# A change to a kernel

A Trainium2 kernel in raw Bass. Each change is traced through the code before it is run; then its result is given, and at the end why.

## The inputs

From the reference program:

~~~python
D_MODEL = 1024
BATCH = 1
SEQ = 1024
DEPTH = 1
PLE_DIM = 256
D_POOL = D_MODEL // 2
POOL_WINDOWS = (2, 4, 8, 16)
N_POOL_GROUPS = len(POOL_WINDOWS)
POOL_GROUP_DIM = D_POOL // N_POOL_GROUPS
SB_HEADS = 8
SB_HEAD_DIM = 64
D_SB = SB_HEADS * SB_HEAD_DIM
Q_BLOCK = 128
D_FF = ((8 * D_MODEL // 3 + 255) // 256) * 256
D_IN = D_POOL + 3 * D_SB + 2 * D_MODEL
RMS_EPS = 1e-6
ML_H = 4
ML_HD = D_MODEL // 8
ML_W = ML_H * ML_HD
ML_CONV = 4
ML_CHUNK = 64
ATT_H = 8
ATT_KV = 2
ATT_HD = 64
ATT_W = ATT_H * ATT_HD
WINDOW = 128
ATT_BLOCK = WINDOW
ROPE_THETA = 10000.0
MIX_W = ML_W + ATT_W
IN_COLS = 4 * ML_W + 2 * ML_H + ATT_W + 2 * ATT_KV * ATT_HD
D_FF_2 = 2816
FFN_CONV = 3
N_MOD = 6
_drawn_inputs = setup_inputs
def setup_inputs(seed=0):
    out = dict(first_inputs(seed))
    for name, value in second_inputs(seed + 1).items():
        if name != "x":
            out[name + "_2"] = value
    return out
def setup_inputs(seed=0):
    import zlib
    import numpy as np
    out = dict(_drawn_inputs(seed))
    spreads = {}
    factors = {'norm_mix': 4.479,
     'pool_scale': 6.354,
     'norm_ffn': 4.471,
     'norm_ple': 200.0,
     'norm_final': 2.759,
     'pre_mix_g_2': 3.991,
     'ml_conv_b_2': 64.0,
     'ml_i_b_2': 200.0,
     'ml_norm_g_2': 24.983,
     'attn_sinks_2': 51.912,
     'attn_norm_g_2': 15.416,
     'post_mix_g_2': 10.343,
     'pre_ffn_g_2': 2.919,
     'ffn_conv_b_2': 7.697,
     'post_ffn_g_2': 11.192}
    for name, (base, spread) in spreads.items():
        noise = np.random.default_rng([zlib.crc32(name.encode()), seed]).standard_normal(out[name].shape)
        drawn = base * np.exp(spread * noise) if base else spread * noise
        out[name] = __import__('jax').numpy.asarray(drawn.astype(out[name].dtype))
    for name, factor in factors.items():
        out[name] = (out[name] * factor).astype(out[name].dtype)
    return out
~~~

## The kernel

This version passes the check below. Parts that the changes do not touch are left out, as marked.

~~~python
from contextlib import ExitStack
import numpy as np
import concourse.bass as bass
from concourse import mybir
F32 = mybir.dt.float32
F32R = mybir.dt.float32r
BF16 = mybir.dt.bfloat16
ACT = mybir.ActivationFunctionType
ALU = mybir.AluOpType
AX = mybir.AxisListType
P = 128
T = 1024
D = 1024
KD = D // P
NB = T // P
HALF = 512
# ... lines 17 to 20 left out
D_SB = 512
# ... lines 22 to 24 left out
ML_H, ML_D = 4, 128
ML_CONV = 4
# ... lines 27 to 32 left out
def _columns():
    at = 0
    for name, n in (
        ("norm_mix", KD), ("norm_ffn", KD), ("norm_ple", KD), ("norm_final", KD), ("pool_scale", 4),
        ("pre_mix_g", KD), ("ml_conv_w", ML_CONV * 8), ("ml_conv_b", 8), ("gate_b", 1), ("ml_norm_g", ML_H),
# ... lines 38 to 58 left out
    half = AT_DIM // 2
# ... lines 60 to 75 left out
SHARED = {name: place for place, names in {
# ... lines 77 to 81 left out
    "y_scaled": ("y_first", "y_scaled2"),
    "gate_sig": ("c_silu", "emb", "pg_sig", "silu", "g_sig", "gelu"),
    "vg_out": ("vg_raw",),
# ... lines 85 to 91 stand in the diff
    "modulation": ("ada", "mod", "gain"),
    "gating_v": ("gate", "gate_scaled", "up", "pg", "pg_emb", "g_a", "g_b"),
    "ml_small": ("ml_ss_scaled", "ml_scale", "ml_den"),
    "at_small": ("o_den", "row_max", "at_max", "sink", "neg_max", "prob_t", "o_tok", "o_normed", "o_out"),
# ... lines 96 to 102 stand in the diff
class Signals:
    def __init__(self, nc, stack, known):
        self.nc, self.stack, self.known = nc, stack, known
# ... lines 106 to 113 left out
    def of(self, name, key, by=1):
        place, sem = self.sem(name)
        self.value[place] += by
        assert (name, key) not in self.at, (name, key)
        self.at[name, key] = self.value[place]
        return sem, by
class Await:
    def __init__(self, signals, engine):
        self.signals, self.engine, self.past = signals, engine, {}
    def wait_ge(self, name, key):
        place, sem = self.signals.sem(name)
        known = self.signals.known
        value = known[name, key] if known else 1
        if self.past.get(place, 0) < value:
            self.past[place] = value
            self.engine.wait_ge(sem, value)
    def own(self, name):
        place, sem = self.signals.sem(name)
        value = self.signals.value[place]
        if self.past.get(place, 0) < value:
            self.past[place] = value
            self.engine.wait_ge(sem, value)
class Pairs:
    def __init__(self, mem):
        self.mem, self.n, self.place, self.emptied = mem, 0, {}, [()] * 4
    def take(self, use, emptied):
# ... lines 140 to 142 left out
        before, self.emptied[i] = self.emptied[i], emptied
        return before
    def begin(self, n, emptied):
        self.n, self.emptied = n, list(emptied)
# ... lines 147 to 197 left out
        for g, par, before in ((1, 0, False), (1, 0, True), (1, 1, False), (1, 1, True), (0, 0, False), (0, 1, False)):
# ... lines 199 to 201 left out
CHUNKS = mixing_chunks()
PER_PAIR = len(CHUNKS) // 4
# ... lines 204 to 206 left out
    return max(i for i, (j, par, g, before, _, first, _) in enumerate(CHUNKS) if fits(j, par, g, first // 4))
def quad_where(fits):
    return max(q for q, (j, par, g, _) in enumerate(QUADS) if fits(j, par, g))
# ... lines 210 to 212 left out
def two_blocks(nc, io, known=None):
    with ExitStack() as ctx:
        S = Signals(nc, ctx, known)
# ... lines 216 to 234 left out
        psum = ctx.enter_context(nc.psum_tensor("psum_mem", [P, 8, HALF], F32))
        pairs = Pairs(psum)
        first = ExitStack()
# ... lines 238 to 288 left out
        CP = ML_CONV - 1
        ml = ExitStack()
        v_ml = sb_in(ml, "v_ml", [P, NB, ML_H, W1])
        qk = sb_in(ml, "qk_ml", [P, 2 * ML_H, CP + T])
        q_ml = [qk[:, h, CP:] for h in range(ML_H)]
        k_ml = [qk[:, ML_H + h, CP:] for h in range(ML_H)]
# ... lines 295 to 318 left out
        o_out = [sb_in(at, f"o_out{i}", [P, 4, P]) for i in range(2)]
# ... lines 320 to 322 left out
        sig_o = [sb_in(ml, f"sig_o{i}", [P, T]) for i in range(ML_H)]
# ... lines 324 to 326 left out
        k_tok = [sb_in(ml, f"k_tok{i}", [P, ML_H, P]) for i in range(2)]
        v_weighted = [sb_in(ml, f"v_weighted{i}", [P, ML_H, W1]) for i in range(2)]
        num = [sb_in(ml, f"num{i}", [P, ML_H, W1]) for i in range(2)]
        num_sq = sb_in(ml, "num_sq", [P, ML_H, P])
        h_norm = [sb_in(ml, f"h_norm{i}", [P, ML_H, P]) for i in range(2)]
        ml_small = [sb_in(ml, f"ml_small{i}", [P, 4, ML_H]) for i in range(2)]
        ml.close()
        GATES = 16
        BESIDE = (GATES,) + tuple(range(16))
# ... lines 336 to 341 stand in the diff
        y = sb_in(ys, "y_mem", [P, KD, T])
        with ExitStack() as xs:
# ... lines 344 to 356 left out
        def vec(name, i=0, n=1):
            return vecs[:, VEC[name] + i:VEC[name] + i + n]
# ... lines 359 to 362 left out
        def block_of(b):
            return slice(b * P, (b + 1) * P)
        def bank(b):
            return psum[:, b, :]
        carried = {i for i, (_, _, g, before, _, _, _) in enumerate(CHUNKS) if g == 1 and not before}
# ... lines 368 to 371 left out
        at_end = {
            "first": [("inv", ("a", 1, "square")), ("inv_v", ("a", 1)), ("sum", ("a", 1)), ("row_v", ("a", 5))],
            "attn": [("y", len(SUMS) - 1), ("weight_lo", LAST), ("mixed", len(QUADS) - 1)],
        }
        def tensor(e):
# ... lines 377 to 385 left out
            def project(use, n, rhs, emptied, blocks=range(KD)):
                for event in pairs.take(use, emptied):
                    w.wait_ge(*event)
                i = n % 2
                for at, b in enumerate(blocks):
                    high, low = w_hi[:, i, block_of(b)], w_lo[:, i, block_of(b)]
# ... lines 392 to 415 left out
            def sum_partitions(stage, row, emptied):
# ... lines 417 to 419 left out
                for half in range(NH):
                    e.matmul(pairs.half(use, half), const("ones"), row[:, half_of(half)], start=True, stop=True,
                             skip_group_check=True).then_inc(*S.of("sum", (stage, half)))
            def turn(out, in_, rows=P):
                ident = consts[0:rows, CONST["ident"]:CONST["ident"] + rows]
                return e.transpose(out, in_, ident)
# ... lines 426 to 463 left out
            def score(i):
                j, par, g, before, n, first, blocks = CHUNKS[i]
# ... lines 466 to 515 left out
            for i in range(len(CHUNKS) + MIX_AFTER + 4):
                j, step = divmod(i, PER_PAIR)
# ... lines 518 to 620 left out
            for event in pairs.take(use, (("v_at", 0),)):
                w.wait_ge(*event)
            w.wait_ge("v_at_raw", 0)
# ... lines 624 to 629 stand in the diff
                for s in BESIDE:
                    n = take("w_gates" if s == GATES else "w_ml")
# ... lines 632 to 643 stand in the diff
                        w.wait_ge("w_hi", n)
                        for k in (k0, k0 + 1):
                            high, low, cols = w_hi[:, i, block_of(k)], w_lo[:, i, block_of(k)], half_of(half)
# ... lines 647 to 651 left out
                            made = e.matmul(bank(6 + half), low, h_hi[:, k, cols], start=False, stop=k == KD - 1,
                                            skip_group_check=True)
# ... lines 654 to 660 stand in the diff
            def attend_scores(n, g):
                first = P if n == 0 else 0
                k0, width = (n - 1) * P + first, 2 * P - first
# ... lines 664 to 668 left out
                for i in range(HG // 2):
                    cols = slice(i * 2 * P, i * 2 * P + width)
                    for b in range(2):
# ... lines 672 to 674 left out
                        e.matmul(bank(b)[:, cols], q_at[h // 2][rows, block_of(n)], k_both[g][rows, k0:k0 + width],
                                 start=True, stop=False, skip_group_check=True)
                    for b in range(2):
                        made = e.matmul(bank(b)[:, cols], ident_bf[:, :], band_bf[:, first:2 * P], start=False, stop=True,
# ... lines 679 to 681 left out
            def attend_mix(n, g, filler):
                first = P if n == 0 else 0
                k0, width = (n - 1) * P + first, 2 * P - first
                kbs = range(width // P)
                for hp in range(HG // 2):
# ... lines 687 to 692 left out
                    for hh in range(2):
                        w.wait_ge("prob", (n, g, 2 * hp + hh))
                        for kb in kbs:
                            made = turn(bank(b)[:, hh * 2 * P + kb * P:hh * 2 * P + (kb + 1) * P],
                                        prob[g][2 * hp + hh][:, block_of(kb)])
# ... lines 698 to 703 left out
                    for hh in range(2):
                        h = g * HG + 2 * hp + hh
                        for kb in kbs:
                            vb = (k0 // P + kb) * P + g * AT_DIM
                            made = e.matmul(bank(4)[:, h * AT_DIM:(h + 1) * AT_DIM],
                                            prob_t[hp][:, hh * 2 * P + kb * P:hh * 2 * P + (kb + 1) * P],
                                            v_at[:, vb:vb + AT_DIM], start=kb == 0, stop=kb == kbs[-1],
# ... lines 711 to 718 stand in the diff
                made.then_inc(*S.of("o_turned", n))
            filler = beside_steps()
# ... lines 721 to 726 left out
            for at_step, (n, g) in enumerate(steps):
# ... lines 728 to 736 left out
            for _ in range(STEPS_BETWEEN // 2):
# ... lines 738 to 742 left out
            for i, row in enumerate((3, 6, 1, 0)):
# ... lines 744 to 746 left out
            for _ in range(STEPS_BETWEEN // 2):
                next(filler)
            def four(name, c, first_bank, lhs, rhs):
                for h in range(ML_H):
                    made = e.matmul(bank(first_bank + h // 2)[:, (h % 2) * W1:(h % 2 + 1) * W1], lhs(h), rhs(h),
                                    start=True, stop=True, skip_group_check=True)
# ... lines 753 to 759 stand in the diff
                else:
                    w.wait_ge("prob", (NB - 1, 1, 2))
                for h in range(ML_H):
                    w.wait_ge("qk_ml", h)
                    w.wait_ge("qk_ml", 4 + h)
                    made = e.matmul(bank(0)[:, block_of(h)], k_ml[h][:, block_of(c)], q_ml[h][:, block_of(c)],
# ... lines 766 to 772 stand in the diff
                    w.wait_ge("o_out", NB - 1)
                for h in range(ML_H):
                    made = turn(bank(5)[:, block_of(h)], k_ml[h][:, block_of(c)])
                made.then_inc(*S.of("k_turned", c))
            def chunk_sums(c):
# ... lines 778 to 786 left out
                four("inter", c, 1, lambda h: q_ml[h][:, block_of(c)], lambda h: state[:, h, :])
                w.wait_ge("k_tok", c)
                w.wait_ge("v_weighted", c)
                four("next", c, 3, lambda h: k_tok[c % 2][:, h, :], lambda h: v_weighted[c % 2][:, h, :])
# ... lines 791 to 794 left out
                for s in range(8, 12):
                    for half in range(NH):
                        w.wait_ge("vg_out", (s, half))
                w.wait_ge("inter_out", (c, ML_H - 1))
                four("intra", c, 1, lambda h: p_tile[c % 2][:, h, :], lambda h: v_ml[:, c, h, :])
            def chunk_out(c):
# ... lines 801 to 807 stand in the diff
                made.then_inc(*S.of("h_turned", c))
            order = (4, 5, 6, 7, 0, 1, 2, 3)
# ... lines 810 to 821 left out
            pairs.begin(231, [(("p_tile", 7), ("num", (7, 0))), (("num", (7, 1)), ("state", (7, 1))),
                              (("state", (7, 3)), ("h_gated", (7, 3))), (("vg_out", (15, 1)),)])
# ... lines 824 to 837 left out
            use = ("sum", "mid")
# ... lines 839 to 842 left out
            for k in range(KD):
                w.wait_ge("square", ("mid", k))
                for half in range(NH):
                    e.matmul(pairs.half(use, half), const("ones"), tmp[:, (k + 1) % 2, half_of(half)], start=k == 0,
                             stop=k == KD - 1, skip_group_check=True).then_inc(*S.of("sum", ("mid", k, half)))
# ... lines 848 to 863 left out
        def scalar(e):
            w = Await(S, e)
            taken, done = [0], [0]
            def ahead(n):
                while done[0] < min(taken[0] + n, len(units)):
# ... lines 869 to 874 left out
                    e.copy(w_hi[:, i, 0:width], w_raw[:, i, 0:width]).then_inc(*S.of("w_hi", c))
# ... lines 876 to 880 left out
            def square(stage, k, out, in_, scale=1.0):
                e.activation(out, in_, ACT.Square, bias=0.0, scale=scale).then_inc(*S.of("square", (stage, k)))
            def inverse(stage, row, t, sums=None, eps=0):
                logarithms()
                for half in range(NH):
                    cols = half_of(half)
                    r = row[:, cols]
                    w.wait_ge("sum", (stage, half) if sums is None else (stage, sums, half))
                    e.activation(r, pairs.half(("sum", stage), half), ACT.Ln, bias=eps_col[:, eps:eps + 1],
                                 scale=1.0 / D).then_inc(*S.of("inv", (stage, half, "ln")))
                    w.own("inv")
                    e.activation(r, r, ACT.Exp, bias=0.0, scale=-0.5).then_inc(*S.of("inv", (stage, half, "exp")))
                    w.own("inv")
                    e.activation(t[:, cols], r, ACT.Square, bias=0.0,
                                 scale=(0.5 / D) ** 0.5).then_inc(*S.of("inv", (stage, half, "square")))
# ... lines 896 to 898 left out
            for k in range(KD):
                w.wait_ge(f"in_x{k}", "first")
                e.activation(h_hi[:, k, :], x_first[:, k, :], ACT.Copy, bias=0.0,
                             scale=vec("norm_mix", k)).then_inc(*S.of("h_hi", ("a", k)))
# ... lines 903 to 913 left out
            def cut_q(j, half, par):
# ... lines 915 to 918 left out
                e.copy(q_both[par][rows, cols], tmp[rows, 0, cols]).then_inc(*S.of("q_hi", (j, half, par)))
            def cut_k(j, half, par):
# ... lines 921 to 924 left out
                e.copy(k_twice[par][rows, cols], tmp[rows, 1, cols]).then_inc(*S.of("k_hi", (j, half, par)))
# ... lines 926 to 950 left out
            for i in range(len(CHUNKS) + MIX_AFTER + 5):
                j, step = divmod(i, PER_PAIR)
# ... lines 953 to 956 left out
                if i < len(CHUNKS):
# ... lines 958 to 962 left out
                    e.activation(fail[i % 2][:, HALF - width:HALF], z, ACT.Sigmoid, bias=0.0,
                                 scale=-1.0).then_inc(*S.of("fail", i))
                    if i >= 4:
                        w.wait_ge("weight_turned", i - 4)
                    e.activation(beta[i % 4][:, 0:width], z, ACT.Sigmoid, bias=0.0,
                                 scale=1.0).then_inc(*S.of("beta", i))
# ... lines 969 to 978 left out
                if i in carried:
                    n, first = CHUNKS[i][4], HALF - CHUNKS[i][6] * P
# ... lines 981 to 1019 left out
            for m in range(KD):
# ... lines 1021 to 1024 left out
                for b, name in enumerate(("g_a", "g_b")):
                    w.wait_ge(name, m)
                    g = tmp[:, b, :]
                    e.activation(g, g, ACT.Sigmoid, bias=0.0, scale=1.0).then_inc(*S.of("g_sig", (m, b)))
# ... lines 1029 to 1041 left out
            for k in range(KD):
# ... lines 1043 to 1045 left out
                e.activation(h_hi[:, k, :], x1[:, k, :], ACT.Copy, bias=0.0,
                             scale=vec("norm_ffn", k)).then_inc(*S.of("h_hi", ("ffn", k)))
            e.activation(c_silu[:, :], vec("c", 0, KD), ACT.Silu, bias=0.0, scale=1.0).then_inc(*S.of("c_silu", 0))
            for g in range(N_GROUPS + 1):
                if g < N_GROUPS:
                    for i in range(g * FFN_GROUP, (g + 1) * FFN_GROUP):
# ... lines 1052 to 1060 left out
                        e.activation(s, s, ACT.Silu, bias=0.0, scale=1.0).then_inc(*S.of("silu", i))
                        if i > 0:
                            unit()
                        if i >= KF - 2:
                            k = i - (KF - 2)
                            w.wait_ge("in_p", k)
                            e.copy(p_hi[:, k, :], tmp[:, 1, :]).then_inc(*S.of("p_hi", k))
# ... lines 1068 to 1070 left out
                        e.copy(hid_hi_a[g % 2][:, i % FFN_GROUP, :], s).then_inc(*S.of("hid_hi", ("a", i)))
                if g > 0:
                    for half in range(2):
                        unit()
                        if g == N_GROUPS:
                            for m in range(4 * half, 4 * half + 4):
                                w.wait_ge("x1", (g - 1, m))
                                w.wait_ge("full", ("up", KF - 1))
                                e.activation(h_hi[:, m, :], x1[:, m, :], ACT.Copy, bias=0.0,
                                             scale=vec("norm_ple", m)).then_inc(*S.of("h_hi", ("ple", m)))
# ... lines 1081 to 1090 left out
            for m in range(KD):
                if m % 4 == 0:
                    unit()
                    for mi in range(4):
# ... lines 1095 to 1097 left out
                        e.copy(emb[mi][:, :], pairs.whole(("pp", m + mi))).then_inc(*S.of("emb", m + mi))
# ... lines 1099 to 1105 left out
                e.activation(s, s, ACT.Sigmoid, bias=0.0, scale=1.0).then_inc(*S.of("pg_sig", m))
# ... lines 1107 to 1110 left out
                square("next", m, row2[:, :] if m == 0 else tmp[:, (at + 2) % 2, :], x1[:, m, :],
                       scale=vec("norm_final", m))
# ... lines 1113 to 1115 left out
            for k in range(KD):
                w.wait_ge("normed", ("mix2", k))
                w.wait_ge("full", ("pg", KD - 1))
                e.activation(h_hi[:, k, :], tmp[:, k % 2, :], ACT.Identity, bias=mod[:, k:k + 1],
                             scale=1.0).then_inc(*S.of("h_hi", ("mix2", k)))
            taken[0] += 2
            ahead(1)
            for k in range(KD):
                w.wait_ge(f"parked{k}", "first")
            w.wait_ge("row_parked", 0)
            w.wait_ge("h_lo", ("mix2", KD - 1))
            def rope_in_of(s):
# ... lines 1128 to 1130 left out
                e.copy(rope_in[s % 2][:, :], pairs.whole(("qk_at", s))).then_inc(*S.of("rope_in", s))
# ... lines 1132 to 1139 left out
            e.copy(tmp[:, 1, :], pairs.whole(("v_at", 0))).then_inc(*S.of("v_at_raw", 0))
            w.wait_ge("full", ("v_at", "turned"))
            e.copy(v_at[:, :], pairs.whole(("v_at", "turned"))).then_inc(*S.of("v_at", 0))
            w.wait_ge("k_both", (AT_KV - 1, 1))
            w.wait_ge("rope_cos", 4)
            def gate_steps():
                f = slice(32, 36)
                w.wait_ge("gate_v", "min")
                e.activation(gate_e[f, :], gate_e[f, :], ACT.Exp, bias=0.0, scale=1.0).then_inc(*S.of("gate_a", "exp"))
                w.own("gate_a")
                e.activation(gate_e[f, :], gate_e[f, :], ACT.Ln, bias=1.0, scale=1.0).then_inc(*S.of("gate_a", "ln"))
# ... lines 1151 to 1156 left out
                e.activation(wt, m, ACT.Exp, bias=m_old, scale=-1.0).then_inc(*S.of("gate_a", "w"))
                w.wait_ge("gate_v", "nf")
                e.activation(nf, nf, ACT.Exp, bias=0.0, scale=-1.0).then_inc(*S.of("gate_a", "nf"))
                w.wait_ge("gate_v", "shift")
                e.activation(i_, g, ACT.Exp, bias=shift_c, scale=1.0).then_inc(*S.of("gate_a", "ws"))
                e.activation(dec, shift_c, ACT.Exp, bias=m_old, scale=1.0).then_inc(*S.of("gate_a", "decay"))
                yield
            gating = gate_steps()
            def beside_out(s, half):
                b, cols = bank(6 + half), half_of(half)
                w.wait_ge("vg", (s, half))
                if s < 8:
                    e.copy(qk[:, s, CP + half * HALF:CP + (half + 1) * HALF], b).then_inc(*S.of("vg_out", (s, half)))
                elif s < 12:
                    if s < 10:
                        w.wait_ge("conv", s - 2)
                    e.copy(tmp[:, s % 2, cols], b).then_inc(*S.of("vg_raw", (s, half)))
                elif s < 16:
                    e.copy(sig_o[s - 12][:, cols], b).then_inc(*S.of("vg_out", (s, half)))
                else:
                    e.copy(gates_raw[:, cols], b[0:36, :]).then_inc(*S.of("vg_out", (s, half)))
# ... lines 1178 to 1184 stand in the diff
                    unit()
                    for step in range(KD):
                        if step in (0, 4):
                            if done:
                                beside_out(*done)
                        elif step in (2, 6) and done and 8 <= done[0] < 12:
                            values_out(*done)
                        if step == 2 and s < 8:
                            next(gating, None)
                        if step in (3, 7):
                            done = (s, step // 4)
                        yield
                beside_out(*done)
            at_scale = AT_DIM ** -0.5
            def attend_scores(n, g):
                first = P if n == 0 else 0
                width = 2 * P - first
# ... lines 1202 to 1204 left out
                e.activation(sink_e, sink_e, ACT.Exp, bias=0.0, scale=1.0).then_inc(*S.of("sink_exp", (n, g)))
                w.wait_ge("neg_max", (n, g))
                for hh in range(HG):
# ... lines 1208 to 1210 left out
                    e.activation(prob[g][hh][:, 0:width], bank(hh % 2)[:, off:off + width], ACT.Exp,
                                 bias=neg_max[:, hh:hh + 1], scale=at_scale,
                                 accum_out=row_sum[:, hh:hh + 1]).then_inc(*S.of("prob", (n, g, hh)))
            def attend_mix(n, g, filler):
# ... lines 1215 to 1220 left out
                e.copy(o3, i3).then_inc(*S.of("prob_t_a", (n, g, 1)))
                next(filler, None)
            def attend_norm(n):
# ... lines 1224 to 1229 left out
                e.activation(ssq[:, 1:2], ssq[:, 0:1], ACT.Ln, bias=eps_col[:, 0:1],
                             scale=1.0 / D_SB).then_inc(*S.of("o_scale", (n, "ln")))
                w.own("o_scale")
                e.activation(ssq[:, 2:3], ssq[:, 1:2], ACT.Exp, bias=0.0,
                             scale=-0.5).then_inc(*S.of("o_scale", n))
# ... lines 1235 to 1240 left out
            for at_step, (n, g) in enumerate(steps):
# ... lines 1242 to 1247 left out
                if g == AT_KV - 1:
                    attend_norm(n)
# ... lines 1250 to 1263 stand in the diff
                w.wait_ge("gate_cols", 0)
                w.wait_ge("d_later", c)
                for h in range(ML_H):
                    e.activation(d[:, h, :], d[:, h, :], ACT.Exp, bias=gate_cols[:, 0, h * NB + c:h * NB + c + 1],
                                 scale=1.0).then_inc(*S.of("d", (c, h)))
# ... lines 1269 to 1274 left out
            def chunk_scores(c):
# ... lines 1276 to 1278 left out
                e.activation(k_tok[c % 2][:, :, :].rearrange("p h t -> p (h t)"), bank(5), ACT.Copy, bias=0.0,
                             scale=k_scale).then_inc(*S.of("k_tok", c))
            def chunk_sums(c):
                if c >= 2:
                    w.wait_ge("h_norm", c - 2)
                for h in range(ML_H):
                    w.wait_ge("inter", (c, 1))
                    e.activation(num[c % 2][:, h, :], bank(1 + h // 2)[:, (h % 2) * W1:(h % 2 + 1) * W1], ACT.Copy,
                                 bias=0.0, scale=gate_cols[:, 1, h * NB + c:h * NB + c + 1]
                                 ).then_inc(*S.of("inter_out", (c, h)))
            def chunk_squares(c):
                ss = ml_small[c % 2][:, 2, :]
                w.wait_ge("num", (c, 1))
                for h in range(ML_H):
                    e.activation(num_sq[:, h, :], num[c % 2][:, h, 0:ML_D], ACT.Square, bias=0.0, scale=1.0,
                                 accum_out=ss[:, h:h + 1]).then_inc(*S.of("num_sq", (c, h)))
            def chunk_norm(c):
                ss = ml_small[c % 2][:, 2, :]
                w.wait_ge("ml_ss_scaled", c)
                e.activation(ss, ss, ACT.Ln, bias=eps_col[:, 0:1], scale=1.0 / ML_D).then_inc(*S.of("ml_inv", (c, "ln")))
# ... lines 1299 to 1314 stand in the diff
                w.wait_ge(f"in_o{j % 2}", j)
                w.wait_ge("vg", (15, 1))
                e.copy(h_hi[:, 4 + j, :], tmp[:, j % 2, :]).then_inc(*S.of("h_hi", ("back", j)))
            chunk_scores(0)
            for c in range(NB):
# ... lines 1320 to 1332 left out
                    weights_end(c + 2)
                if c == EARLY:
# ... lines 1335 to 1352 stand in the diff
            w.wait_ge("h_lo_g", ("ml", 7))
            w.wait_ge("h_lo", ("back", 3))
            w.wait_ge("intra", (7, 1))
            w.wait_ge("h_turned", 7)
            for m in range(KD):
# ... lines 1358 to 1365 left out
                e.activation(y[:, m, :], out, ACT.Copy, bias=0.0,
                             scale=gain[:, KD + m:KD + m + 1]).then_inc(*S.of("y_scaled", m))
# ... lines 1368 to 1372 left out
            for k in range(KD):
# ... lines 1374 to 1378 left out
                else:
                    w.wait_ge("sum", ("mid", k - 2, 1))
                square("mid", k, tmp[:, (k + 1) % 2, :], x_mid[:, k, :])
            ahead(2)
            w.wait_ge("sum", ("mid", 6, 1))
            inverse("mid", next_row, tmp[:, 1, :], sums=7)
            for k in range(KD):
                w.wait_ge("normed", ("ffn2", k))
                w.wait_ge("full", ("out2", KD - 1))
                e.activation(h_hi[:, k, :], tmp[:, k % 2, :], ACT.Identity, bias=mod[:, 3 * KD + k:3 * KD + k + 1],
                             scale=1.0).then_inc(*S.of("h_hi", ("ffn2", k)))
# ... lines 1390 to 1394 left out
            w.wait_ge("ffn_zero", 1)
            for g in range(N_GROUPS + 1):
                if g < N_GROUPS:
                    for i in range(g * FFN_GROUP, (g + 1) * FFN_GROUP):
                        for n, name in enumerate(("gate2", "up2")):
# ... lines 1400 to 1402 left out
                            if i > 0:
                                w.wait_ge("ffn_conv", (i - 1, n))
                            e.copy(ffn_in[n][:, FP:], pairs.whole((name, i))).then_inc(*S.of("ffn_in", (i, n)))
                            if n == 0:
                                s = tmp[:, i % 2, :]
                                w.wait_ge("ffn_conv", (i, 0))
                                e.activation(s, s, ACT.Gelu_apprx_tanh, bias=0.0, scale=1.0).then_inc(*S.of("gelu", i))
                        w.wait_ge("ffn_prod", i)
                        if g >= 2:
                            w.wait_ge("full", ("w_down2", g - 2, KD - 1))
                        e.copy(hid_hi_b[g % 2][:, i % FFN_GROUP, :], tmp[:, i % 2, :]).then_inc(
                            *S.of("hid_hi", ("b", i)))
                if g > 0:
                    for half in range(2):
                        unit()
                        for m in range(4 * half, 4 * half + 4):
                            if g == 1:
                                w.wait_ge("full", ("w_down2", 0, m))
                                w.wait_ge("x_mid_g" if m % 3 == 2 else "x_mid", m)
                                e.copy(y[:, m, :], pairs.whole(("w_down2", 0, m))).then_inc(*S.of("y_first", (0, m)))
                            if g == N_GROUPS:
# ... lines 1424 to 1430 left out
                                e.activation(y[:, m, :], y[:, m, :], ACT.Copy, bias=0.0,
                                             scale=gain[:, 3 * KD + m:3 * KD + m + 1]).then_inc(*S.of("y_scaled2", m))
            w.wait_ge("row_v", ("ffn2", 6))
            inverse("ffn2", norm_row, tmp[:, 1, :])
        def vector(e):
# ... lines 1436 to 1543 left out
            for i in range(len(CHUNKS) + MIX_AFTER + 5):
                j, step = divmod(i, PER_PAIR)
# ... lines 1546 to 1549 left out
                if i < len(CHUNKS):
                    before, n, width = CHUNKS[i][3], CHUNKS[i][4], CHUNKS[i][6] * P
                    first = HALF - width
# ... lines 1553 to 1834 left out
            def attend_scores(n, g):
                first = P if n == 0 else 0
# ... lines 1837 to 1886 left out
                e.tensor_scalar(dst, src[:, 0:T], weight_of(0), bias, ALU.mult, ALU.add).then_inc(*S.of("tap", (name, key, 0)))
# ... lines 1888 to 1909 left out
            def gate_steps():
                f = slice(32, 36)
                w.wait_ge("vg_out", (16, 0))
                w.wait_ge("vg_out", (16, 1))
# ... lines 1914 to 1992 left out
            w.wait_ge("o_parked0", NB - 2)
# ... lines 1994 to 2020 left out
            def chunk_sums(c):
                w.wait_ge("inter_out", (c, ML_H - 1))
# ... lines 2023 to 2027 left out
            def chunk_den(c):
# ... lines 2029 to 2033 left out
                w.own("h_norm")
# ... lines 2035 to 2042 left out
            def chunk_norm(c):
                ss, sc = (ml_small[c % 2][:, i, :] for i in (2, 3))
                w.wait_ge("num_sq", (c, ML_H - 1))
                w.own("ml_den")
                e.tensor_tensor(ss, ss, sc, ALU.mult).then_inc(*S.of("ml_ss_scaled", c))
            def chunk_scale(c):
                r, ss, sc = (ml_small[c % 2][:, i, :] for i in (1, 2, 3))
                w.wait_ge("ml_inv", c)
                e.tensor_tensor(sc, ss, r, ALU.mult).then_inc(*S.of("ml_scale", c))
                w.own("ml_scale")
                if EARLY <= c - 2:
                    w.wait_ge("h_hi", ("ml", c - 2))
                    w.wait_ge("h_lo_g", ("ml", c - 2))
                elif c >= 2:
                    w.wait_ge("h_turned", c - 2)
                e.tensor_tensor(h_norm[c % 2][:, :, :], num[c % 2][:, :, 0:ML_D],
                                sc.unsqueeze(2).to_broadcast([P, ML_H, ML_D]), ALU.mult).then_inc(*S.of("h_norm", c))
# ... lines 2060 to 2074 stand in the diff
                e.tensor_tensor(h_lo[:, 4 + j, :], tmp[:, j % 2, :], h_hi[:, 4 + j, :].bitcast(F32),
                                ALU.subtract).then_inc(*S.of("h_lo", ("back", j)))
            chunk_scores(0)
            for c in range(NB):
# ... lines 2079 to 2081 left out
                if c > 0:
                    chunk_scale(c - 1)
                chunk_sums(c)
# ... lines 2085 to 2100 stand in the diff
            w.wait_ge("h_hi", ("ml", 7))
            w.wait_ge("h_lo_g", ("ml", 7))
            for m in range(KD):
# ... lines 2104 to 2109 left out
                e.scalar_tensor_tensor(out=x_mid[:, m, :], in0=x_mid[:, m, :], scalar=vec("norm_final", m),
# ... lines 2111 to 2126 left out
            w.wait_ge("sum", ("mid", 7, 1))
# ... lines 2128 to 2131 left out
            for n in range(2):
                e.memset(ffn_in[n][:, 0:FP], 0.0).then_inc(*S.of("ffn_zero", n))
            w.own("ffn_zero")
            for g in range(N_GROUPS + 1):
                if g < N_GROUPS:
                    for i in range(g * FFN_GROUP, (g + 1) * FFN_GROUP):
                        s = tmp[:, i % 2, :]
                        for n, (c, dst) in enumerate(((i, s), (KF + i, ffn_value[:, :]))):
# ... lines 2140 to 2146 left out
                            else:
                                w.own("ffn_prod")
                            taps(ffn_in[n], dst, FFN_CONV, lambda q: vec("ffn_conv_w", 2 * KF * q + c),
# ... lines 2150 to 2152 left out
                        e.tensor_tensor(s, s, ffn_value[:, :], ALU.mult).then_inc(*S.of("ffn_prod", i))
# ... lines 2154 to 2172 left out
        def gpsimd(e):
            w = Await(S, e)
            taken, done = [0], [0]
# ... lines 2176 to 2207 left out
            for i in range(len(CHUNKS)):
                j, step = divmod(i, PER_PAIR)
# ... lines 2210 to 2338 left out
            def early_out(h):
                w.wait_ge("h_hi", ("early", h))
                e.tensor_tensor(h_lo[:, h, 0:EARLY * P], q_ml[h][:, 0:EARLY * P],
                                h_hi[:, h, 0:EARLY * P].bitcast(F32),
                                ALU.subtract).then_inc(*S.of("h_lo_g", ("early", h)))
# ... lines 2344 to 2394 left out
        def sync(e):
            w = Await(S, e)
            taken, done = [0], [0]
# ... lines 2398 to 2555 left out
            def attention_back(j):
                if j >= 2:
                    w.wait_ge("h_hi", ("back", j - 2))
                    w.wait_ge("h_lo", ("back", j - 2))
                else:
                    w.wait_ge("vg_turned", (10 + j, 1))
                e.dma_start(tmp[:, j % 2, :], io["o_park"][j]).then_inc(*S.of(f"in_o{j % 2}", j, 16))
# ... lines 2563 to 2614 left out
def stripes(w, first=0, last=None, k=KD, m=1):
# ... lines 2616 to 2681 left out
~~~

## The check

Each version is built for the chip and then run in the instruction-level simulator with its race detector on. The run must end, and the outputs must be finite and agree with the reference within bounds. A version can fail by a data race, a semaphore race, a deadlock, NaN or inf, wrong values, a read of memory that it has not written, or a refusal by the build. The simulator fills memory that was never written with NaN and refuses most reads of bytes that still belong to an earlier tile.

## Change 1, to the kernel above

~~~diff
--- before.py
+++ after.py
@@ -85,7 +85,7 @@
     "prob": ("prob_t_a", "sink_exp", "o_scale"),
     "mixed_hi": ("ya_hi", "pl_hi"),
     "ffn_hi": ("p_hi", "hid_hi", "ffn_in"),
-    "ml_act": ("ml_inv", "num_sq", "inter_out", "k_tok", "d", "h_early"),
+    "ml_act": ("ml_inv", "num_sq", "inter_out", "k_tok", "d"),
     "consts_v": ("eps", "mask", "band"),
     "ffn_lo": ("p_lo", "hid_lo"),
     "mixed_lo": ("ya_lo", "pl_lo"),
@@ -96,7 +96,7 @@
     "u_steps": ("u_sum", "u_mean", "u_zero", "u", "u_centred", "pooled"),
     "branches": ("by_a", "by_b", "merged"),
     "rotated": ("rot_sin", "q_at", "k_both"),
-    "tap": ("conv_zero", "ffn_zero", "conv", "ffn_conv", "ffn_prod", "early_gated"),
+    "tap": ("conv_zero", "ffn_zero", "conv", "ffn_conv", "ffn_prod", "early_gated", "h_early"),
     "normed_sum": ("y_normed", "x_final", "y_add"),
     "normed_sum_g": ("y_normed_g", "x_mid_g", "x_out_g"),
 }.items() for name in names}
@@ -336,6 +336,8 @@
         def steps_beside(at_step):
             return 3 if at_step < NB else 2
         STEPS_FIRST, STEPS_BETWEEN, STEPS_CHUNK = 4, 8, 4
+        OPENED = (2, 2, 4, 5)
+        GATED_FROM = OPENED
         EARLY = 5
         FP = FFN_CONV - 1
         ys = ExitStack()
@@ -624,6 +626,7 @@
             for b in range(NB):
                 made = turn(pairs.whole(use)[:, block_of(b)], tmp[:, 1, block_of(b)])
             made.then_inc(*S.of("full", use))
+            turns = []
             def beside_steps():
                 emptied = [("v_at", 0), ("v_at", 0)]
                 to_turn = None
@@ -632,12 +635,15 @@
                     i = n % 2
                     for step in range(KD):
                         half, k0 = step // 4, 2 * (step % 4)
-                        if to_turn and step in (1, 5):
+                        if to_turn and step in (2, 6):
                             w.wait_ge("vg_raw", to_turn)
+                            if turns:
+                                w.wait_ge(*turns[-1])
                             for b in range(4):
-                                made = turn(bank(6 + to_turn[1])[:, block_of(b)],
+                                made = turn(bank(5)[:, block_of(b)],
                                             tmp[:, to_turn[0] % 2, block_of(4 * to_turn[1] + b)])
                             made.then_inc(*S.of("vg_turned", to_turn))
+                            turns.append(("vg_out", to_turn))
                             to_turn = None
                         if k0 == 0:
                             w.wait_ge(*emptied[half])
@@ -654,7 +660,7 @@
                         if k == KD - 1:
                             made.then_inc(*S.of("vg", (s, half)))
                             unit_end[n] = ("vg", (s, half))
-                            emptied[half] = ("vg_out", (s, half))
+                            emptied[half] = ("vg_raw" if 8 <= s < 12 else "vg_out", (s, half))
                             if 8 <= s < 12:
                                 to_turn = (s, half)
                         yield
@@ -711,8 +717,9 @@
                                             skip_group_check=True)
                     made.then_inc(*S.of("o_sum", (n, g, hp)))
             def attend_out(n):
-                if n > 0:
-                    w.wait_ge("o_out", n - 1)
+                if turns:
+                    w.wait_ge(*turns[-1])
+                turns.append(("o_out", n))
                 w.wait_ge("o_normed", n)
                 for j in range(4):
                     made = turn(bank(5)[:, block_of(j)], o_tok[n % 2][:, block_of(j)])
@@ -753,7 +760,11 @@
                     if h % 2:
                         made.then_inc(*S.of(name, (c, h // 2)))
             def chunk_done(c):
-                return ("h_gated", (c, ML_H - 1)) if c >= EARLY else ("h_early", c)
+                for h in range(ML_H):
+                    if c >= GATED_FROM[h]:
+                        w.wait_ge("h_gated", (c, h))
+                if c < EARLY:
+                    w.wait_ge("h_early", c)
             def chunk_scores(c):
                 if c > 0:
                     w.wait_ge("p_tile", c - 1)
@@ -766,7 +777,7 @@
                                     start=True, stop=True, skip_group_check=True)
                 made.then_inc(*S.of("ml_scores", c))
                 if c > 2:
-                    w.wait_ge(*chunk_done(c - 3))
+                    chunk_done(c - 3)
                 elif c > 0:
                     w.wait_ge("k_tok", c - 1)
                 else:
@@ -801,7 +812,7 @@
                 if c < NB - 2:
                     w.wait_ge("k_tok", c + 2)
                 else:
-                    w.wait_ge(*chunk_done(c - 1))
+                    chunk_done(c - 1)
                 w.wait_ge("h_norm", c)
                 for h in range(ML_H):
                     made = turn(bank(5)[:, block_of(h)], h_norm[c % 2][:, h, :])
@@ -1178,7 +1189,7 @@
             def values_out(s, half):
                 w.wait_ge("vg_turned", (s, half))
                 e.copy(v_ml[:, 4 * half:4 * half + 4, s - 8, 0:ML_D],
-                       bank(6 + half).rearrange("p (b d) -> p b d", b=4)).then_inc(*S.of("vg_out", (s, half)))
+                       bank(5).rearrange("p (b d) -> p b d", b=4)).then_inc(*S.of("vg_out", (s, half)))
             def beside_steps():
                 done = None
                 for s in BESIDE:
@@ -1250,14 +1261,18 @@
                 next(filler)
             for _ in gating:
                 pass
-            for s in range(8):
+            for i, s in enumerate((0, 4, 1, 5, 2, 6, 3, 7)):
                 w.wait_ge("conv", s)
                 e.activation(qk[:, s, CP:], qk[:, s, CP:], ACT.Silu, bias=0.0, scale=1.0).then_inc(*S.of("qk_ml", s))
+                if i == 4:
+                    for _ in range(STEPS_BETWEEN // 2):
+                        next(filler)
+                    w.wait_ge("o_parked0", NB - 2)
+                    w.wait_ge("o_turned", NB - 1)
+                    next(filler)
             w.wait_ge("o_parked1", NB - 1)
-            w.wait_ge("o_parked0", NB - 2)
-            w.wait_ge("o_turned", NB - 1)
             w.wait_ge("o_out", NB - 1)
-            for _ in range(STEPS_BETWEEN):
+            for _ in range(STEPS_BETWEEN // 2 - 1):
                 next(filler)
             def weights_end(c):
                 d = d_tile[c % 2]
@@ -1299,16 +1314,14 @@
                 w.own("ml_inv")
                 e.activation(ss, ss, ACT.Exp, bias=0.0, scale=-0.5).then_inc(*S.of("ml_inv", c))
             def chunk_out(c):
-                if c < EARLY:
-                    w.wait_ge("h_turned", c)
-                    e.copy(qk[:, 0:ML_H, CP + c * P:CP + (c + 1) * P],
-                           bank(5).rearrange("p (h t) -> p h t", h=ML_H)).then_inc(*S.of("h_early", c))
-                else:
+                if c >= EARLY:
                     w.wait_ge("h_gated", (c, ML_H - 1))
                     w.wait_ge("vg", (15, 1))
                     e.copy(h_hi[:, 0:ML_H, block_of(c)], h_norm[c % 2][:, :, :]).then_inc(*S.of("h_hi", ("ml", c)))
             def early_out(h):
                 w.wait_ge("early_gated", h)
+                if GATED_FROM[h] < EARLY:
+                    w.wait_ge("h_gated", (EARLY - 1, h))
                 w.wait_ge("vg", (15, 1))
                 e.copy(h_hi[:, h, 0:EARLY * P], q_ml[h][:, 0:EARLY * P]).then_inc(*S.of("h_hi", ("early", h)))
             def attention_back(j):
@@ -1335,18 +1348,23 @@
                     for _ in filler:
                         pass
                     ahead(2)
+                    attention_back(0)
+                if c in OPENED:
                     w.own("vg_out")
                     for h in range(ML_H):
-                        e.activation(sig_o[h][:, :], sig_o[h][:, :], ACT.Sigmoid, bias=0.0,
-                                     scale=1.0).then_inc(*S.of("sig_o", h))
+                        if OPENED[h] == c:
+                            e.activation(sig_o[h][:, :], sig_o[h][:, :], ACT.Sigmoid, bias=0.0,
+                                         scale=1.0).then_inc(*S.of("sig_o", h))
                     logarithms()
-                    for j in range(2):
-                        attention_back(j)
                 if c == EARLY + 1:
-                    for h in range(ML_H):
+                    attention_back(1)
+                    for h in range(2):
                         early_out(h)
-                    for j in range(2, 4):
-                        attention_back(j)
+                    attention_back(2)
+                if c == EARLY + 2:
+                    for h in range(2, ML_H):
+                        early_out(h)
+                    attention_back(3)
             chunk_norm(NB - 1)
             chunk_out(NB - 1)
             w.wait_ge("state", (7, 3))
@@ -2060,15 +2078,23 @@
             def chunk_out(c):
                 w.wait_ge("h_turned", c)
                 for h in range(ML_H):
-                    w.wait_ge("sig_o", h)
-                    e.scalar_tensor_tensor(out=h_norm[c % 2][:, h, :], in0=bank(5)[:, block_of(h)],
-                                           scalar=vec("ml_norm_g", h), in1=sig_o[h][:, block_of(c)], op0=ALU.mult,
-                                           op1=ALU.mult).then_inc(*S.of("h_gated", (c, h)))
+                    if c >= GATED_FROM[h]:
+                        w.wait_ge("sig_o", h)
+                        e.scalar_tensor_tensor(out=h_norm[c % 2][:, h, :] if c >= EARLY else q_ml[h][:, block_of(c)],
+                                               in0=bank(5)[:, block_of(h)], scalar=vec("ml_norm_g", h),
+                                               in1=sig_o[h][:, block_of(c)], op0=ALU.mult,
+                                               op1=ALU.mult).then_inc(*S.of("h_gated", (c, h)))
+                if c < EARLY:
+                    h0 = sum(c >= first for first in GATED_FROM)
+                    e.tensor_copy(qk[:, h0:ML_H, CP + c * P:CP + (c + 1) * P],
+                                  bank(5).rearrange("p (h t) -> p h t", h=ML_H)[:, h0:ML_H, :]
+                                  ).then_inc(*S.of("h_early", c))
             def early_out(h):
-                done = q_ml[h][:, 0:EARLY * P]
+                n = min(GATED_FROM[h], EARLY)
+                done = q_ml[h][:, 0:n * P]
                 w.wait_ge("sig_o", h)
-                w.wait_ge("h_early", EARLY - 1)
-                e.scalar_tensor_tensor(out=done, in0=done, scalar=vec("ml_norm_g", h), in1=sig_o[h][:, 0:EARLY * P],
+                w.own("h_early")
+                e.scalar_tensor_tensor(out=done, in0=done, scalar=vec("ml_norm_g", h), in1=sig_o[h][:, 0:n * P],
                                        op0=ALU.mult, op1=ALU.mult).then_inc(*S.of("early_gated", h))
             def attention_back(j):
                 w.wait_ge("h_hi", ("back", j))
@@ -2085,16 +2111,17 @@
                 if c + 1 < NB:
                     chunk_scores(c + 1)
                 chunk_den(c)
-                if c > EARLY:
+                if c > 0:
                     chunk_out(c - 1)
+                for h in range(ML_H):
+                    if c == OPENED[h] + 1:
+                        early_out(h)
                 if c == EARLY + 1:
-                    for j in range(2):
-                        attention_back(j)
-                    for h in range(ML_H):
-                        early_out(h)
+                    attention_back(0)
+                    attention_back(1)
                 if c == EARLY + 2:
-                    for j in range(2, 4):
-                        attention_back(j)
+                    attention_back(2)
+                    attention_back(3)
             chunk_norm(NB - 1)
             chunk_scale(NB - 1)
             chunk_out(NB - 1)
~~~

### Trace

1. Inventory of the diff, in order.
 - SHARED: `h_early` moves from place `ml_act` to place `tap`.
 - `OPENED = (2, 2, 4, 5)` and `GATED_FROM` are added.
 - Tensor `beside_steps`: value transposes move from banks 6/7 at steps 1/5 to bank 5 at steps 2/6, with a `turns` list. `emptied` becomes `vg_raw` for s 8..11.
 - Tensor `attend_out`: waits on `turns[-1]`.
 - `chunk_done` now waits itself, per head; two call sites change.
 - Scalar `values_out` reads bank 5.
 - Scalar: SiLU order is 0,4,1,5,2,6,3,7, and the filler and park waits are split.
 - Scalar `chunk_out` loses the early copy; `early_out` gains an `h_gated` wait.
 - Scalar chunk loop: sigmoids at c=2,4,5; `attention_back` at c=5,6,6,7.
 - Vector `chunk_out`, `early_out` and chunk loop are altered to match.

2. Semaphore owner of `h_early`. Its increment was on a scalar `e.copy` and is now on vector `e.tensor_copy`. `tap` holds `conv`, `ffn_conv` and `early_gated`, incremented by vector code. The move keeps one incrementing engine per place, and `S.of("h_early", c)` occurs once per c in 0..4. No semaphore race follows.

3. Could the value transposes overwrite bank 5 before a reader ends? With GATES first, s=8 is unit 9, so steps 72..79. `vg` (8,0) ends at step 3, and `to_turn=(8,0)` turns at step 6. It waits on the last `turns` entry, either `("o_out", n)` or `("vg_out", ...)`. Each entry names the reader of the previous bank 5 contents, and each new use appends its own. The chain is complete between these two kinds.

4. Is bank 6/7 released correctly? `vg_raw` (s, half) is the scalar copy of bank 6+half to `tmp`. For s 8..11 nothing else touches that bank, so the s=12 first matmul waiting on `vg_raw` (11, half) is enough. The `tmp[s % 2]` slot is rewritten for s=10 after scalar's own earlier waits on `vg_turned` (8, ·) in `values_out`. Closed by those waits.

5. Handing bank 5 to the chunks. `chunk_scores(0)` waits `o_out` 7. The last value turn is (11,1), at step 2 of unit 13, index 106. The calling lines are partly left out. The total is 17·8 = 136; 4 + 40 from `steps_beside` + 64 if each of 16 attention steps takes four more gives 108 before `STEPS_BETWEEN`. So index 106 would precede the last `attend_out`, and `o_out` 7 implies `vg_out` (11,1). The count closes exactly: 108 + 8 + 5·4 = 136 when c reaches EARLY.

6. Are `sig_o` tiles complete when opened? s=13 ends with its half 1 copy at step 0 of the next unit, index 120, needing 121 calls. After c=1 the count is 116+8 = 124. s=14 needs 129; after c=3 the count is 132. s=15 is drained at c=5, at the latest by `for _ in filler`. Then `w.own("vg_out")` orders the same-engine read after write. Each value of `OPENED` fits this count.

7. Split waits in scalar. Filler calls are 4 + 1 + 3 = 8, as before. Indices 108..111 write only `sig_o[0]` half 0 (108); index 112 writes half 1, after `o_parked0` and `o_turned`; 113..115 copy nothing out; index 116 follows `o_parked1` and `o_out`. Whether half 0 shares bytes with an attention tile rests on left-out allocations. The selective placement of `next(filler)` matches an overlap starting with half 1, but the printed lines cannot prove it.

8. SiLU order. `known["qk_ml", h]` is recorded from the new order: key 4 gets 2, key 3 gets 7, key 7 gets 8. Tensor waits on h and 4+h are therefore right. Scalar reaches i=4 having no step that tensor's `o_turned` 7 needs later: `attend_norm(7)` was issued in the loop.

9. Early chunks on vector. c=0,1: h0=0, all four heads copied. c=2,3: heads 0,1 gated and 2,3 copied. c=4: heads 0..2 gated and 3 copied. The output `q_ml[h][:, block_of(c)]` was read by scores and inter of chunk c; vector waits `h_turned` c, a later tensor instruction, and the Trainium skill states matmuls complete in program order. The one PSUM operand, fp32 SBUF output and per-partition scalar are legal on VectorE.

10. Each block gated once? Head 0: `early_out` at c=3 covers blocks 0,1 and `chunk_out` covers 2,3,4. Head 2: c=5 covers 0..3, block 4 gated directly. Head 3: c=6 covers 0..4. `w.own("h_early")` fences the copies. Scalar then reads blocks 0..4 after `early_gated` and `h_gated` (4, h), or for head 3 `early_gated` alone, which covers all five. No gap.

11. Bank 5 in chunks. `k_turned` c+3 waits `chunk_done(c)`: c=1 waits `h_early`; c=3 waits `h_gated` heads 0,1 plus `h_early`; c=5 waits all four heads. Every bank 5 reader is named.

12. Can the move to vector deadlock? Tensor scores(c+2) now waits for vector's chunk_out(c-1), behind `chunk_den(c)`. scores(c+2) already needs `p_tile` c+1, which vector makes after `chunk_sums(c)`, so inter(c) already precedes it. Whether intra(c) does too is in left-out loop lines; a cycle would need it after.

13. Back transfers. Scalar at c=6: back(1), early 0,1, back(2); the last needs DMA 2, which needs vector's back(0) in its c=6 trip, and scalar back(0) was at c=5. Vector back(1) needs scalar back(1), issued before scalar's block on DMA 2. At c=7, scalar early 2,3 need vector trips 5 and 6, and vector back(3) needs scalar back(3), which waits only for `h_lo` back 1. No cycle.

14. Weighing. No printed line yields a fault. The riskiest new access is the bank 5 transpose of the values, closed by `w.wait_ge(*turns[-1])`. Remaining doubts are a wait cycle through unseen loop order and an overlap under `sig_o[0]`. A pass is the forecast.

Verdict before the run: it passes the check (chance of passing: 73 in 100).

### Result

The version passed the check. It also gave the right result on a Trainium2 chip.

## Why change 1 passed

A near version failed with a data race:

~~~text
PsumBankConflict: PSUM bank conflict (core 0): DVE READ(psum_mem) and the earlier Activation READ(psum_mem) both use PSUM bank 5, partitions 0-31, and nothing orders them: the earlier instruction is Activation instruction #1004 and engine DVE is only synchronized with Activation instructions through #1003.
Prior Instruction I-15872 : ACT TensorCopy wait:S[s_h_turned]>=3 out=[dt.float32@qk_ml_set+2313:[[8216, 128], [1027, 2], [1, 128]]] in=[dt.float32@psum_mem_set+2816:[[4096, 128], [1, 256]]]  update:S[s_ml_act]++1
[cut]
~~~

From that version to this one:

~~~diff
--- before.py
+++ after.py
@@ -86,5 +86,5 @@
     "mixed_hi": ("ya_hi", "pl_hi"),
     "ffn_hi": ("p_hi", "hid_hi", "ffn_in"),
-    "ml_act": ("ml_inv", "num_sq", "inter_out", "k_tok", "d", "h_early"),
+    "ml_act": ("ml_inv", "num_sq", "inter_out", "k_tok", "d"),
     "consts_v": ("eps", "mask", "band"),
     "ffn_lo": ("p_lo", "hid_lo"),
@@ -97,5 +97,5 @@
     "branches": ("by_a", "by_b", "merged"),
     "rotated": ("rot_sin", "q_at", "k_both"),
-    "tap": ("conv_zero", "ffn_zero", "conv", "ffn_conv", "ffn_prod", "early_gated"),
+    "tap": ("conv_zero", "ffn_zero", "conv", "ffn_conv", "ffn_prod", "early_gated", "h_early"),
     "normed_sum": ("y_normed", "x_final", "y_add"),
     "normed_sum_g": ("y_normed_g", "x_mid_g", "x_out_g"),
@@ -1315,10 +1315,5 @@
                 e.activation(ss, ss, ACT.Exp, bias=0.0, scale=-0.5).then_inc(*S.of("ml_inv", c))
             def chunk_out(c):
-                if c < EARLY:
-                    h0 = sum(c >= first for first in GATED_FROM)
-                    w.wait_ge("h_turned", c)
-                    e.copy(qk[:, h0:ML_H, CP + c * P:CP + (c + 1) * P],
-                           bank(5).rearrange("p (h t) -> p h t", h=ML_H)[:, h0:ML_H, :]).then_inc(*S.of("h_early", c))
-                else:
+                if c >= EARLY:
                     w.wait_ge("h_gated", (c, ML_H - 1))
                     w.wait_ge("vg", (15, 1))
@@ -2090,9 +2085,14 @@
                                                in1=sig_o[h][:, block_of(c)], op0=ALU.mult,
                                                op1=ALU.mult).then_inc(*S.of("h_gated", (c, h)))
+                if c < EARLY:
+                    h0 = sum(c >= first for first in GATED_FROM)
+                    e.tensor_copy(qk[:, h0:ML_H, CP + c * P:CP + (c + 1) * P],
+                                  bank(5).rearrange("p (h t) -> p h t", h=ML_H)[:, h0:ML_H, :]
+                                  ).then_inc(*S.of("h_early", c))
             def early_out(h):
                 n = min(GATED_FROM[h], EARLY)
                 done = q_ml[h][:, 0:n * P]
                 w.wait_ge("sig_o", h)
-                w.wait_ge("h_early", n - 1)
+                w.own("h_early")
                 e.scalar_tensor_tensor(out=done, in0=done, scalar=vec("ml_norm_g", h), in1=sig_o[h][:, 0:n * P],
                                        op0=ALU.mult, op1=ALU.mult).then_inc(*S.of("early_gated", h))
~~~

Bank 5 holds `h_norm` turned, one 128-column block per head. In chunks 2, 3 and 4 some heads are gated and the rest are copied out plain. Both operations wait for `h_turned` of that chunk, and the gated read also waits for `sig_o`.

The near version gave the plain copy to scalar. Its message shows that copy waiting on `s_h_turned>=3`, the third increment, so chunk 2. It reads 256 columns from element 2816 = 5·512 + 256, which are heads 2 and 3. The DVE instruction is not identified. It is likely the `scalar_tensor_tensor` of head 0 in the same chunk, since vector waited only for `h_turned` and `sig_o`. The PSUM page counts reads by two engines in one bank and quadrant as a collision, even at disjoint columns, and the message agrees.

Here `e.tensor_copy(qk[:, h0:ML_H, ...` stands in vector's `chunk_out`, behind the gated reads, so one engine's queue does both. Scalar keeps only the `c >= EARLY` branch, which reads `h_norm`. `h_early` therefore moves to place `tap`, and `w.own("h_early")` fences vector's own copies before `early_out`. The next writers of bank 5 are held by `chunk_done`, which waits for each gated head and for `h_early`. In the kernel before the change, chunks below `EARLY` were read only by scalar and later ones only by vector.

The trace in hindsight. The forecast was right. Step 11, with steps 9 and 10, carried it: bank 5 writers wait for every reader, and every block is gated once. No step asked whether two engines read bank 5 together in chunks 2 to 4. Step 2 noticed the move to vector but judged only its semaphore. Step 11 names the wrong waiter for c=5: there is no `k_turned` 8, and it is the transpose behind `h_turned` 6 that waits for `chunk_done(5)`. Its finding stands.

Step 13 is false where back(3) "waits only for `h_lo` back 1". Its DMA also waits for `h_hi` back 1, and scalar's copy for `in_o1` and `vg` (15, 1); its finding of no cycle stands.

Steps 5 and 6 rest on an assumed 64 filler calls, steps 7 and 12 on left-out allocations and loop lines. The pass settles step 7's overlap and step 12's cycle for this version.

To carry over. When a change splits one PSUM bank's contents between a gated read and a plain copy, check that both reads sit on one engine or that a wait orders them. Reads of disjoint columns in the same bank and quadrant still collide.
